# A change to a kernel

A Trainium2 kernel in raw Bass. Each change is traced through the code before it is run; then its result is given, and at the end why.

## The inputs

From the reference program:

~~~python
D_MODEL = 1024
BATCH = 1
SEQ = 256
DEPTH = 4
N_MIXERS = 3
HEAD_DIM = 64
RMS_EPS = 1e-6
NSA_HEADS = 16
NSA_GROUPS = 4
NSA_REP = NSA_HEADS // NSA_GROUPS
NSA_KV = NSA_GROUPS * HEAD_DIM
CMP_BLOCK = 32
CMP_STRIDE = 16
CMP_HIDDEN = 256
SLC_BLOCK = 64
SLC_TOPK = 16
WINDOW = 512
WIN_QBLOCK = 128
NSA_Q_CHUNK = 64
NSA_IN = NSA_HEADS * HEAD_DIM + 6 * NSA_KV + 3 * NSA_HEADS
NSA_SPLITS = [NSA_HEADS * HEAD_DIM + i * NSA_KV for i in range(7)]
MOBA_HEADS = 16
MOBA_BLOCK = 256
MOBA_TOPK = 3
MOBA_Q_CHUNK = 32
CONV_WIDTH = 3
D_FF = -(-8 * D_MODEL // (3 * 256)) * 256
DEPTH_2 = 2
MEM_LEN = 256
N_MIXERS_2 = 2
N_LAYERS_A = (DEPTH_2 + 1) // 2
N_LAYERS_B = DEPTH_2 // 2
MEM_HEADS = 4
MEM_HEAD_DIM = 128
MEM_W = MEM_HEADS * MEM_HEAD_DIM
CHUNK = 128
A_WIDTH = D_MODEL
A_GROUPS = 8
A_GROUP_DIM = A_WIDTH // A_GROUPS
MLA_HEADS = 8
Q_LORA = 512
KV_LORA = 256
NOPE_DIM = 128
ROPE_DIM = 64
V_DIM = 128
QK_DIM = NOPE_DIM + ROPE_DIM
ROPE_BASE = 10000.0
Q_BLOCK = 128
def setup_inputs(seed=0):
    out = dict(first_inputs(seed))
    for name, value in second_inputs(seed + 1).items():
        if name != "x":
            out[name + "_2"] = value
    return out
def setup_inputs(seed=0):
    import zlib
    import numpy as np
    out = dict(_drawn_inputs(seed))
    spreads = {}
    factors = {'mem_norm_g_2': 3.344,
     'mem_qn_g_2': 4.887,
     'mem_kn_g_2': 3.466,
     'a_ln_b_2': 2.711,
     'b_q_norm_g_2': 3.79,
     'b_qn_g_2': 3.256,
     'b_kn_g_2': 5.362,
     'moe_b_group_2': 3.065,
     'moe_b_expert_2': 3.12}
    for name, (base, spread) in spreads.items():
        noise = np.random.default_rng([zlib.crc32(name.encode()), seed]).standard_normal(out[name].shape)
        drawn = base * np.exp(spread * noise) if base else spread * noise
        out[name] = __import__('jax').numpy.asarray(drawn.astype(out[name].dtype))
    for name, factor in factors.items():
        out[name] = (out[name] * factor).astype(out[name].dtype)
    return out
~~~

## The kernel

This version passes the check below. Parts that the changes do not touch are left out, as marked.

~~~python
import math
from contextlib import ExitStack
import concourse.bass as bass
import numpy as np
from concourse import mybir
from concourse.alu_op_type import AluOpType as ALU
F32 = mybir.dt.float32
F32R = mybir.dt.float32r
BF16 = mybir.dt.bfloat16
I32 = mybir.dt.int32
ACT = mybir.ActivationFunctionType
AX = mybir.AxisListType.X
P = 128
T = 2
S = T * P
D = 1024
KD = D // P
PIECE = 2048
RING = 3
LOOKAHEAD = 2
FF = 256
SLOTS = 512
# ... lines 23 to 30 left out
MLA_H, NOPE, ROPE, VD = 8, 128, 64, 128
QK = NOPE + ROPE
N_GROUP, PER_GROUP = 4, 8
N_EXPERT = N_GROUP * PER_GROUP
WHOLE = 4
# ... lines 36 to 44 left out
        self.at = 0
# ... lines 46 to 76 left out
def build(nc, a, out):
    ctx = ExitStack()
    with ctx:
        def sb(name, shape, dt=F32):
            return ctx.enter_context(nc.sbuf_tensor(name, shape, dt))
        def sem(name):
            return ctx.enter_context(nc.semaphore(name))
        bank = [ctx.enter_context(nc.psum_tensor(f"bank{i}", [P, 512], F32)) for i in range(8)]
        raw = sb("raw", [P, RING, PIECE])
# ... lines 86 to 88 left out
        at_z = -(-nc.sbuf_base // 32) * 32
        z = sb("z", [P, T, 3072])
        side = sb("side", [P, T, 2048])
        o = z[:, :, 0:1536]
        at_x = -(-nc.sbuf_base // 32) * 32
        xh = sb("xh", [P, 12, S], F32R)
        xl = sb("xl", [P, 12, S], F32R)
        at_qT = -(-nc.sbuf_base // 32) * 32
        qT = sb("qT", [P, 8, S])
        at_kT = -(-nc.sbuf_base // 32) * 32
        kT = sb("kT", [P, 16, S])
# ... lines 100 to 107 stand in the diff
        row_l = over_tile("row_l", [P, T, KD, P], at_kT + 4 * T * D)
        more_probs = over_tile("more_probs", [P, 1024], at_x + 4 * 8 * S, F32)
        probT_slots = over_tile("probT_slots", [P, 1024], at_x + 4 * (12 + 8) * S, F32)
        strips_h = over_tile("strips_h", [P, 8, 2, STRIPS], at_kT)
        strips_l = over_tile("strips_l", [P, 8, 2, STRIPS], at_kT + 4 * 16 * STRIPS)
        rope_tmp = over_tile("rope_tmp", [P, 2 * S], at_x + 4 * 2 * S, F32)
        rope_odd = over_tile("rope_odd", [P, 4, S], at_x + 4 * 4 * S, F32)
        key_pairs = over_tile("key_pairs", [P, 2, NCMP + S], at_kT + 4 * 8 * S, F32)
# ... lines 116 to 175 left out
        hk = side[:, 0, FF:FF + P].rearrange("p (k c) -> p k c", k=2)
        hv = sb("hv", [P, 2, NSA_G, NSA_R, 32])
        vbd = mqT[:, :, :].rearrange("p g (r d) -> p g r d", r=NSA_R)
        pc = side[:, 1, 0:D].rearrange("p (t g r c) -> p t g r c", t=T, g=NSA_G, r=NSA_R)
        pcT = side[:, 1, D:2 * D].rearrange("p (t g s) -> p t g s", t=T, g=NSA_G)
        cs = side[:, 0, 512:1024].rearrange("p (t n c) -> p t n c", t=T, n=16)
        cm = sb("cm", [P, T, 16])
        cr = sb("cr", [P, T, 16])
# ... lines 184 to 190 stand in the diff
        larger = sb("larger", [P, N_EXPERT], BF16)
        unit_rows = sb("unit_rows", [P, 4, N_EXPERT])
        unit_cols = sb("unit_cols", [P, 4])
        same_tile = sb("same_tile", [P, N_EXPERT])
        expert_rows = sb("expert_rows", [P, 2, N_EXPERT])
        turns = sb("turns", [P, PER_TILE])
        unit_expert = sb("unit_expert", [P, 1], I32)
        cwa = sb("cwa", [P, T, WHOLE])
# ... lines 199 to 219 left out
        gN2 = sb("gN2", [P, 2, KD])
# ... lines 221 to 226 left out
        sinb = sb("sinb", [P, T, ROPE // 2])
        krr = sb("krr", [P, T, ROPE])
# ... lines 229 to 235 stand in the diff
        act_z_read = sem("act_z_read")
        dve_z_read = sem("dve_z_read")
# ... lines 238 to 332 left out
        whole_added = sem("whole_added")
# ... lines 334 to 336 left out
        slots_gathered = sem("slots_gathered")
        slot_heads = sem("slot_heads")
        slot_tails = sem("slot_tails")
# ... lines 340 to 346 left out
        slot_weights_copied = sem("slot_weights_copied")
        y_head = sem("y_head")
        y_tail = sem("y_tail")
        block = ctx.enter_context(nc.Block())
        def wait(eng, s, n):
            if not isinstance(n, int) or n > 0:
                eng.wait_ge(s, n)
        def flat(x, n=16):
            return x[:, 0:8, :].rearrange("p a b -> p (a b)")
# ... lines 356 to 363 left out
        def walk(e):
# ... lines 365 to 418 left out
            for i in range(2):
# ... lines 420 to 430 left out
                else:
# ... lines 432 to 440 left out
                    def pick(b, f):
# ... lines 442 to 468 left out
        def tile_of(n):
            return (n - WHOLE) // PER_TILE
        def tiles_of(n):
            return (0, 1) if n < WHOLE else (tile_of(n),)
        def jobs_before(n):
            return 2 * n if n < WHOLE else WHOLE + n
        def spot(n, s):
            return s if n < WHOLE else n % 2
        def gate_up_bank(n):
            return 4 if n else 2
        def gate_up_used(n):
            return 2 if n == 0 else 5 if n == 1 else 3 * n + 1
# ... lines 481 to 488 stand in the diff
            return bank[{"nsa": (7, 0, 1), "moba": (0, 1, 7), "mla": (7, 2, 3), "gmlp": (3, 2, 7)}[part][u % 3]]
        def probs(u):
# ... lines 491 to 508 left out
        def probT_in(eng, n):
            wait(eng, probT_copied, n + 1)
# ... lines 511 to 578 left out
        def flips_mla():
# ... lines 580 to 584 left out
            ropes = ([(s, d, m, 1.0) for s, d, m in flips_of_pairs(side, 1536, kT, 4, 8)]
                     + [(s, ((kT[:, 12 + 2 * f:14 + 2 * f, :], parity[:, 0:1]), (rope_odd[:, 2 * f:2 * f + 2, :], parity[:, 1:2])), m, None)
                        for f, (s, d, m) in enumerate(flips_of_pairs(q_rope, 0, kT, 4))])
            return keys + queries[0:1], queries[1:2], queries[2:4] + flips_memq(832, qkg[:, 1:2]) + ropes
        def flips_mixing():
            return [([side[:, 0, (4 * f + g) * P:(4 * f + g + 1) * P] for g in range(4)],
                     wsT[:, 4 * f:4 * f + 4, :], P, 1.0) for f in range(2)]
        width_of = []
        raw_slot = []
        def plan_moe(i):
# ... lines 595 to 601 stand in the diff
        def strip_spots(x, f):
            kind, g = f // 2, 2 * (f % 2)
            return [x[HD * s:HD * (s + 1), :, kind, NCMP * g:NCMP * (g + 2)].rearrange("p j (g c) -> p j g c", g=2) for s in range(2)]
# ... lines 605 to 610 left out
        nothing = lambda *x, **y: None
# ... lines 612 to 614 left out
        walk(plan | dict(gemm_in=plan_in, gemm_out=lambda w, K, **_: width_of.extend([PIECE] * (K // 2)),
                         glu=lambda units, *x, **_: width_of.extend([PIECE] * (3 * units)),
                         nsa_compress=lambda j: width_of.extend([PIECE] * 4), moe=plan_moe,
# ... lines 618 to 620 left out
                         mla=lambda w, chunk, dst, pick: plan_in(w, 8, 2, [chunk], dst)))
        raw_slot.extend(n % RING for n in range(len(raw_slot), len(width_of)))
# ... lines 623 to 629 stand in the diff
            def load(n, dsts, srcs):
                wait(sp, tail_made, raw_last[n] + 1)
                for dst, src in zip(dsts, srcs):
                    sp.dma_start(dst, src).then_inc(piece_loaded[raw_slot[n]], 16)
            def gemm_in(w, k0, K, chunks, dst, gelu=False, back=1, defer=False, between=None, pick=None, at={}):
# ... lines 635 to 657 left out
            def glu(units, up, down, loaded=None, between=nothing):
                def gate_up_piece(u, k0, slot):
                    to = raw[:, slot, :].rearrange("p (k g n) -> p k g n", k=4, g=2)
                    for w in range(2):
                        sp.dma_start(to[:, :, w, :], up(u, w, k0).rearrange("(k p) n -> p k n", p=P))\
                            .then_inc(piece_loaded[slot], 16)
                def down_piece(u, slot):
                    to = raw[:, slot, :].rearrange("p (k n) -> p k n", k=2)
                    for j in range(2):
                        sp.dma_start(to[:, j, :], down(u, j)).then_inc(piece_loaded[slot], 16)
                n = c.piece
                for i in range(2):
                    sp.wait_ge(tail_made, n + i - RING + 1)
# ... lines 671 to 674 left out
                with sp.Fori(1, units) as u:
                    m = 3 * u + (n - 3)
                    sp.wait_ge(tail_made, m - RING + 1)
                    gate_up_piece(u, 0, n % RING)
                    sp.wait_ge(tail_made, m - RING + 2)
                    gate_up_piece(u, 4, (n + 1) % RING)
                    sp.wait_ge(tail_made, m - RING + 3)
                    down_piece(u - 1, (n + 2) % RING)
                n += 3 * (units - 1)
                sp.wait_ge(tail_made, n - RING + 1)
# ... lines 685 to 720 left out
            def load_memory():
# ... lines 722 to 725 left out
                for dst, src in ((final_gain, a["norm_final"].rearrange("(o n) -> o n", o=1)),
                                 (ln_gain, a["a_ln_g_2"]), (ln_bias, a["a_ln_b_2"])):
                    sp.dma_start(dst, src.broadcast_to([P, D])).then_inc(wide_loaded, 16)
            def moe(i):
                expert = {0: 0}
                def gate_up_piece(n, half):
                    to = raw_at(c.piece).rearrange("p (w k n) -> p w k n", w=2, k=4)
                    rows = "(k p) n -> p k n" if n < WHOLE else "(p k) n -> p k n"
                    load(c.piece, [to[:, w, :, :] for w in range(2)],
                         [a[name][i, expert[n]].rearrange(rows, k=KD)[:, 4 * half:4 * half + 4, :]
                          for name in ("moe_w_gate_2", "moe_w_up_2")])
                    c.piece += 1
                def down_piece(n):
                    to = raw_at(c.piece).rearrange("p (j n) -> p j n", j=2)
                    load(c.piece, [to[:, j, :] for j in range(2)],
                         [a["moe_w_down_2"][i, expert[n], j * P:(j + 1) * P, :] for j in range(2)])
                    c.piece += 1
# ... lines 743 to 759 left out
            wait(sp, h_ready, c.h)
# ... lines 761 to 763 left out
        def _(pe):
# ... lines 765 to 785 left out
            def prep(src, K, gain, source, first=0):
# ... lines 787 to 801 left out
                for k0, n in fills_of(K, gain, first):
                    if source == "h":
                        pe.wait_ge(h_ready, c.h - (2 if k0 < 4 and c.halves else 0))
# ... lines 805 to 916 left out
            def glu(units, up, down, loaded=None, between=nothing):
                v0 = c.unit
                def gate_up_piece(k0, slot, first=4):
                    for kk in range(4):
                        if first == 2 and (kk % 2 == 0 or k0 + kk == 1):
                            pe.wait_ge(split_tail, c.splits(k0 + kk))
                        for t in range(T):
                            ins = three(bank[first + t][:, :], xh[:, k0 + kk, t * P:(t + 1) * P],
                                        xl[:, k0 + kk, t * P:(t + 1) * P],
                                        lambda r: r[:, slot, kk * 512:(kk + 1) * 512], k0 + kk == 0, k0 + kk == KD - 1)
                    ins.then_inc(piece_used, 1)
# ... lines 928 to 934 left out
                def down_piece(slot, first, final, beside=None):
                    k0 = 10 if final else 8
                    order = [(j, t, hf) for j in range(2) for t in range(T) for hf in range(2)]
                    if final:
                        order = [(j, t, hf) for hf in range(2) for t in range(T) for j in range(2)]
                    for i, (j, t, hf) in enumerate(order):
                        x0, x1 = xh[:, k0 + j, t * P:(t + 1) * P], xl[:, k0 + j, t * P:(t + 1) * P]
                        y = bank[2 * t + hf][:, :]
                        at = j * 1024 + hf * 512
                        nc.tensor.matmul(y, x0, head[:, slot, at:at + 512], start=first and j == 0,
                                         stop=False, skip_group_check=True)
                        nc.tensor.matmul(y, x0, tail[:, slot, at:at + 512], start=False,
                                         stop=False, skip_group_check=True)
                        ins = nc.tensor.matmul(y, x1, head[:, slot, at:at + 512], start=False,
                                               stop=final and j == 1, skip_group_check=True)
                        if final and j == 1 and i < 7:
                            ins.then_inc(output_ready, 1)
                        if beside and i == 3:
                            beside()
                    ins.then_inc(piece_used, 1)
# ... lines 955 to 992 left out
            def attend(part, jobs, beside={}):
                flips_copied()
                units = units_of(jobs)
                for i in range(len(units) + 3):
                    if i < len(units):
                        unit, u = units[i], c.job + i
                        s = score_bank(part, u)
                        wait(pe, prob_ready, 2 * (u - 2))
# ... lines 1001 to 1017 left out
                    if i >= 3:
                        unit, u = units[i - 3], c.job + i - 3
                        probT_in(pe, u)
                        wait(pe, o_ready, u)
# ... lines 1022 to 1247 left out
            def moe(i):
# ... lines 1249 to 1282 left out
                        .then_inc(bases_summed, 1)
                def spread_bases():
# ... lines 1285 to 1301 stand in the diff
                            ins = nc.tensor.transpose(bank[2 + s // 2][:, at:at + P], pick[:, t, s * P:(s + 1) * P].bitcast(F32),
                                                      ident[:, :])
                    ins.then_inc(pick_turned, 1)
                def weights_of_slots():
# ... lines 1306 to 1308 left out
                    for s in range(4):
                        for t in range(T):
                            for k, x in enumerate((pick[:, t, :], pick_two[t])):
# ... lines 1312 to 1315 left out
                def gate_up_piece(n, half, beside={}):
                    pe.wait_ge(tail_made, c.piece + 1)
# ... lines 1318 to 1329 stand in the diff
                            ins.then_inc(piece_used, 1)
                        if kk in beside:
                            beside[kk]()
                    c.piece += 1
# ... lines 1334 to 1338 left out
                def first_down(t, beside=None):
# ... lines 1340 to 1342 left out
                    for j in range(2):
                        x0, x1 = ah[:, j, t * P:(t + 1) * P], al[:, j, t * P:(t + 1) * P]
# ... lines 1345 to 1388 left out
                def down_piece(n, beside=None):
                    pe.wait_ge(gated_tail, 2 * v0 + jobs_before(n + 1))
                    pe.wait_ge(tail_made, c.piece + 1)
                    if n == WHOLE:
                        pe.wait_ge(whole_added, T * i + 1)
                    elif n == last_of(0) + 1:
                        pe.wait_ge(pick_copied, i + 1)
                    elif n == last_of(1) + 1:
                        pe.wait_ge(y_tail, y0 + 2)
                    elif n == last_of(2) + 1:
                        pe.wait_ge(y_tail, y0 + 4)
                    firsts = (0,) + tuple(last_of(s) + 1 for s in range(-1, 3))
                    lasts = tuple(last_of(s) for s in range(-1, 4))
                    r = c.piece % RING
                    for j in range(2):
                        for s in tiles_of(n):
                            b = spot(n, s)
                            x0, x1 = ah[:, j, b * P:(b + 1) * P], al[:, j, b * P:(b + 1) * P]
                            for hf in range(2):
                                y = bank[2 * (s % 2) + hf][:, :]
                                at = j * D + hf * 512
                                nc.tensor.matmul(y, x0, head[:, r, at:at + 512], start=(n in firsts and j == 0),
                                                 stop=False, skip_group_check=True)
                                nc.tensor.matmul(y, x0, tail[:, r, at:at + 512], start=False, stop=False,
                                                 skip_group_check=True)
                                ins = nc.tensor.matmul(y, x1, head[:, r, at:at + 512], start=False,
                                                       stop=(n in lasts and j == 1), skip_group_check=True)
                        if j == 0 and beside:
                            beside()
                    ins.then_inc(piece_used, 1)
                    c.piece += 1
                def scatter():
                    pe.wait_ge(y_tail, y0 + 6)
# ... lines 1422 to 1435 stand in the diff
                logits(0)
                gate_up_piece(0, 0, {0: lambda: logits(KD // 2), 1: scores})
                first_tiles({(0, 0): count_pairs, (0, 1): sum_ranks, (1, 1): sum_bases, (1, 2): lambda: flip_of(0)})
                first_down(0, turn_second)
                first_down(1)
# ... lines 1441 to 1461 stand in the diff
                c.h += 4
                c.halves = True
# ... lines 1464 to 1475 left out
        def _(act):
            c = Tally()
            def make_head(n, width):
                act.wait_ge(piece_loaded[raw_slot[n]], 32 * raw_turn[n])
                wait(act, piece_used, n - RING + 1)
                nc.scalar.activation(head[:, n % RING, 0:width], raw_at(n)[:, 0:width], ACT.Copy).then_inc(head_made, 1)
# ... lines 1482 to 1493 left out
            def setup():
# ... lines 1495 to 1500 left out
                nc.scalar.activation(gT[:, 0:EARLY], bank[0][:, 0:EARLY], ACT.Copy).then_inc(gains_ready, 1)
                act.wait_ge(gains_ready, 1)
            def late_setup():
                act.wait_ge(gains_banked, 2)
                nc.scalar.activation(gT[:, EARLY:124], bank[7][:, EARLY:124], ACT.Copy)
                nc.scalar.activation(rT[:, 0:88], bank[7][:, 128:216], ACT.Copy).then_inc(gains_ready, 1)
            def last_setup(n):
                act.wait_ge(small_loaded, 16 * 13)
                nc.scalar.activation(wrh, wr[:, :, :, :], ACT.Copy).then_inc(router_heads, 1)
                act.wait_ge(angles_ready, 1)
                nc.scalar.activation(sinb[:, :, :], ang[:, 0, :, :], ACT.Sin)
                nc.scalar.activation(cosb[:, :, :], ang[:, 0, :, :], ACT.Sin, scale=0.5).then_inc(sines_ready, 1)
            def prep(src, K, gain, source, first=0):
# ... lines 1514 to 1517 left out
                for k0, n in fills_of(K, gain, first):
# ... lines 1519 to 1524 left out
                    else:
                        for i in range(n):
                            g = gain + k0 + i
                            ins = nc.scalar.activation(xh[:, x + i, :], b[:, i * S:(i + 1) * S], ACT.Copy,
                                                       scale=gT[:, g:g + 1])
# ... lines 1530 to 1533 left out
                    if source == "x" and k0 == 2:
                        act.wait_ge(first_loaded, 16)
                        nc.scalar.activation(head[:, 0, 0:1024], raw[:, 0, 0:1024], ACT.Copy).then_inc(first_head, 1)
                if source == "x":
                    act.wait_ge(piece_loaded[0], 32)
                    nc.scalar.activation(head[:, 0, 1024:2048], raw[:, 0, 1024:2048], ACT.Copy).then_inc(head_made, 1)
                    make_head(1, width_of[1])
            def stats(src, width):
                wait(act, h_ready, c.h)
                for t in range(T):
                    n = T * c.norm + t
                    wait(act, squares, n - 1)
                    nc.scalar.activation(junk[:, t, 0:width], src(t), ACT.Square, accum_out=ss[:, n:n + 1]).then_inc(squares, 1)
                c.norm += 1
            def chunk_out(norm, chunk, dst, gelu):
# ... lines 1549 to 1552 left out
                for t in range(T if gelu else 1):
                    r = T * norm + t
                    y = dst(t, c0, width)
                    nc.scalar.activation(y, as_dst(bank[pair + t][:, 0:width], y), ACT.Gelu if gelu else ACT.Copy, scale=rstd[:, r:r + 1]).then_inc(act_z_read, 1)
# ... lines 1557 to 1590 left out
            def glu(units, up, down, loaded=None, between=nothing):
                v0 = c.unit
                r = T * (c.norm - 1)
                def silu(u, first=4):
                    for t in range(T):
                        nc.scalar.activation(sil[:, t, :], bank[first + t][:, 0:FF], ACT.Silu,
                                             scale=rstd[:, r + t:r + t + 1]).then_inc(silu_done, 1)
                def gated_heads(v, k0=8):
                    for t in range(T):
                        act.wait_ge(gatedT, 2 * v + (t + 1))
                        nc.scalar.activation(xh[:, k0:k0 + 2, t * P:(t + 1) * P],
                                             bank[6 + t][:, 0:2 * P].rearrange("p (j s) -> p j s", j=2),
                                             ACT.Copy).then_inc(gated_head, 1)
                def head_of(u, m):
                    act.wait_ge(piece_loaded[m % RING], 32 * u + 32 * (m // RING + 1))
                    act.wait_ge(piece_used, 3 * u + (m - RING + 1))
                    nc.scalar.activation(head[:, m % RING, :], raw[:, m % RING, :], ACT.Copy).then_inc(head_made, 1)
# ... lines 1608 to 1642 left out
            def attend(part, jobs, beside={}):
                units = units_of(jobs)
                for i in range(len(units) + 3):
                    if i < len(units):
                        unit, u = units[i], c.job + i
                        wait(act, probT_ready, u - 3)
                        for t, ((lo, hi), (at, to)) in enumerate(zip(spans(unit), key_spans(unit))):
                            n = 2 * u + t
                            act.wait_ge(max_ready, 2 * u + 2)
                            if unit[t]["scale"]:
                                act.wait_ge(head_rstd, unit[t]["scale"][2])
                            nc.scalar.activation(probs(u)[:, lo:hi], score_bank(part, u)[:, at:to], ACT.Exp,
                                                 scale=scale_of(unit[t], t) if unit[t]["scale"] else 1.0,
# ... lines 1656 to 1660 left out
                    if 2 <= i < len(units) + 2:
                        w = spans(units[i - 2])[1][1]
                        act.wait_ge(probT_ready, u + 1)
                        wait(act, pv_ready, u - 1)
                        nc.scalar.activation(probsT_of(u)[:, 0:w], bank[4 + u % 2][:, 0:w], ACT.Copy).then_inc(probT_copied, 1)
# ... lines 1666 to 1681 left out
            def nsa_compress(j):
# ... lines 1683 to 1685 left out
                nc.scalar.activation(position_row, bank[7][HD:HD + 1, :], ACT.Copy).then_inc(position_copied, 1)
            def nsa_gelu(j):
# ... lines 1688 to 1692 left out
                nc.scalar.activation(hidden_w, hidden_w, ACT.Exp, scale=-2.0 * math.sqrt(2.0 / math.pi)).then_inc(hidden_exp, 1)
# ... lines 1694 to 1716 left out
            def nsa(j, w, chunk, dst):
                act.wait_ge(act_z_read, c.act_z)
                act.wait_ge(dve_z_read, c.dve_z)
                nc.scalar.activation(gate[:, :, :], z[:, :, 2560:2608], ACT.Exp, scale=-1.0).then_inc(gate_exp, 1)
# ... lines 1721 to 1832 left out
                        12: deferred_step})
                step()
# ... lines 1835 to 1844 stand in the diff
                        b = spot(n, s)
                        r = rstd[:, n0 + s:n0 + s + 1] if n < WHOLE else cg[:, s, PER_TILE:PER_TILE + 1]
                        nc.scalar.activation(sil[:, b, :], bank[gate_up_bank(n) + b][:, 0:FF], ACT.Silu, scale=r)\
                            .then_inc(silu_done, 1)
                def first_silu(t):
# ... lines 1850 to 1853 left out
                    nc.scalar.activation(sil[:, t, :], bank[gate_up_bank(0) + t][:, 0:FF], ACT.Silu,
                                         scale=rstd[:, n0 + t:n0 + t + 1]).then_inc(silu_done, 1)
                def first_heads(t):
                    act.wait_ge(gatedT, 2 * v0 + t + 1)
                    nc.scalar.activation(ah[:, :, t * P:(t + 1) * P], bank[6 - t][:, 0:2 * P].rearrange("p (j s) -> p j s", j=2),
                                         ACT.Copy).then_inc(gated_head, 1)
                def gated_heads(n):
                    act.wait_ge(gatedT, 2 * v0 + jobs_before(n + 1))
                    if n < WHOLE:
                        nc.scalar.activation(ah[:, :, :], bank[6][:, :].rearrange("p (j s) -> p j s", j=2), ACT.Copy)\
                            .then_inc(gated_head, 2)
                    else:
                        b = spot(n, 0)
                        nc.scalar.activation(ah[:, :, b * P:(b + 1) * P],
                                             bank[6 + b][:, 0:2 * P].rearrange("p (j s) -> p j s", j=2),
                                             ACT.Copy).then_inc(gated_head, 1)
                def y_heads(s):
# ... lines 1871 to 1877 stand in the diff
                make_head(c0 + 2, PIECE)
                act.wait_ge(router_shifted, 2 * i + 1)
                nc.scalar.activation(rt[:, 1, :, 0:4], rt[:, 0, :, 0:4], ACT.Exp).then_inc(router_exp, 1)
                for t in range(T):
                    nc.scalar.activation(row_h[:, t, :, :], h[:, t, :].rearrange("q (p k) -> q k p", k=KD), ACT.Copy)\
# ... lines 1883 to 1891 left out
                make_head(c0 + 3, PIECE)
                make_head(c0 + 4, PIECE)
                make_head(c0 + 5, PIECE)
                act.wait_ge(weights_ready, i + 1)
                nc.scalar.activation(cwr[:, :, :, 0, :], cw[:, :, :, :], ACT.Copy).then_inc(weight_heads, 1)
                make_head(c0 + 6, PIECE)
# ... lines 1898 to 1930 stand in the diff
                c.unit += 18
                c.h += 4
# ... lines 1933 to 1941 left out
        def _(dve):
# ... lines 1943 to 1950 left out
            def make_tail(n, width):
                dve.wait_ge(head_made, n + 1)
                s = n % RING
                nc.vector.tensor_tensor(tail[:, s, 0:width], raw_at(n)[:, 0:width], head[:, s, 0:width].bitcast(F32),
                                        ALU.subtract).then_inc(tail_made, 1)
# ... lines 1956 to 2000 left out
            def prep(src, K, gain, source, first=0):
# ... lines 2002 to 2024 left out
                if source == "x":
                    dve.wait_ge(head_made, 1)
                    nc.vector.tensor_tensor(tail[:, 0, 1024:2048], raw[:, 0, 1024:2048], head[:, 0, 1024:2048].bitcast(F32),
                                            ALU.subtract).then_inc(tail_made, 1)
# ... lines 2029 to 2072 left out
            def early_tails(f, b):
                def run():
                    dve.wait_ge(split_head, c.split + 1)
                    nc.vector.tensor_tensor(xl[:, 2 * f:2 * f + 2, :], bank[b][:, :].rearrange("p (k s) -> p k s", k=2),
                                            xh[:, 2 * f:2 * f + 2, :].bitcast(F32), ALU.subtract).then_inc(split_tail, 1)
# ... lines 2078 to 2088 left out
            def glu(units, up, down, loaded=None, between=nothing):
# ... lines 2090 to 2097 left out
                def gated_tails(v, k0=8):
                    for t in range(T):
                        dve.wait_ge(gated_head, 2 * v + (t + 1))
                        x = xh[:, k0:k0 + 2, t * P:(t + 1) * P].bitcast(F32)
                        nc.vector.tensor_tensor(xl[:, k0:k0 + 2, t * P:(t + 1) * P],
                                                bank[6 + t][:, 0:2 * P].rearrange("p (j s) -> p j s", j=2), x,
                                                ALU.subtract).then_inc(gated_tail, 1)
# ... lines 2105 to 2143 left out
            def attend(part, jobs, beside={}):
                units = units_of(jobs)
                for i in range(len(units) + 3):
# ... lines 2147 to 2151 left out
                    if i < len(units):
# ... lines 2153 to 2164 left out
                        if unit[0]["scale"]:
                            link(ins)
                            dve.wait_ge(head_rstd, unit[0]["scale"][2])
# ... lines 2168 to 2324 left out
            def conv(half):
# ... lines 2326 to 2331 left out
                for f in range(2 * half, 2 * half + 2):
# ... lines 2333 to 2335 left out
                    nc.vector.tensor_tensor(xl[:, x:x + 2, :], y, xh[:, x:x + 2, :].bitcast(F32),
                                            ALU.subtract).then_inc(split_tail, 1)
# ... lines 2338 to 2390 left out
            def turn(src, x, g, n, t1, t2):
                hw = ROPE // 2
                link(nc.vector.tensor_tensor(x, src, g.unsqueeze(1).unsqueeze(1).broadcast_to([P, T, n, ROPE]), ALU.mult))
                x1, x2 = x[:, :, :, 0:hw], x[:, :, :, hw:ROPE]
# ... lines 2395 to 2459 left out
            def moe(i):
# ... lines 2461 to 2469 left out
                def row_tail(t):
                    dve.wait_ge(row_heads, T * i + t + 1)
                    nc.vector.tensor_tensor(row_l[:, t, :, :], h[:, t, :].rearrange("q (p k) -> q k p", k=KD),
                                            row_h[:, t, :, :].bitcast(F32), ALU.subtract).then_inc(row_tails, 1)
# ... lines 2474 to 2584 left out
                def weigh_slots():
# ... lines 2586 to 2591 left out
                    nc.vector.tensor_tensor(cw[:, 1, :, :], cw[:, 1, :, :], cw[:, 0, :, :], ALU.subtract).then_inc(weights_ready, 1)
# ... lines 2593 to 2596 left out
                def sum_weights():
                    dve.wait_ge(slot_weights, i + 1)
                    nc.vector.tensor_reduce(cg[:, :, :].unsqueeze(3),
                                            bank[7][:, 0:8 * (PER_TILE + 1)].rearrange("p (s a n) -> p s n a", s=4, a=2),
                                            AX, ALU.add).then_inc(slot_weights_copied, 1)
                def first_gate(t):
                    dve.wait_ge(silu_done, 2 * v0 + t + 1)
                    nc.vector.scalar_tensor_tensor(actb[:, t, :], bank[gate_up_bank(0) + t][:, FF:2 * FF], cwa[:, t, 0:1],
                                                   sil[:, t, :], ALU.mult, ALU.mult).then_inc(gated, 1)
                def first_tail(t):
# ... lines 2607 to 2616 stand in the diff
                        w = cwa[:, s, n:n + 1] if n < WHOLE else cg[:, s, (n - WHOLE) % PER_TILE:(n - WHOLE) % PER_TILE + 1]
                        dve.wait_ge(silu_done, 2 * v0 + jobs_before(n) + m + 1)
                        nc.vector.scalar_tensor_tensor(actb[:, b, :], bank[gate_up_bank(n) + b][:, FF:2 * FF], w,
                                                       sil[:, b, :], ALU.mult, ALU.mult).then_inc(gated, 1)
                def gated_tails(n):
                    dve.wait_ge(gated_head, 2 * v0 + jobs_before(n + 1))
                    if n < WHOLE:
                        nc.vector.tensor_tensor(al[:, :, :], bank[6][:, :].rearrange("p (j s) -> p j s", j=2),
                                                ah[:, :, :].bitcast(F32), ALU.subtract).then_inc(gated_tail, 2)
                    else:
                        b = spot(n, 0)
                        x = ah[:, :, b * P:(b + 1) * P].bitcast(F32)
                        nc.vector.tensor_tensor(al[:, :, b * P:(b + 1) * P],
                                                bank[6 + b][:, 0:2 * P].rearrange("p (j s) -> p j s", j=2), x,
                                                ALU.subtract).then_inc(gated_tail, 1)
                def add_whole(t):
                    dve.wait_ge(piece_used, c0 + 3 * (WHOLE - 1) + 5)
                    for hf in range(2):
                        x = h[:, t, hf * 512:(hf + 1) * 512]
                        ins = nc.vector.tensor_tensor(x, x, bank[2 * t + hf][:, :], ALU.add)
                    ins.then_inc(whole_added, 1)
                def y_tails(s):
# ... lines 2639 to 2646 stand in the diff
                top_two()
                weigh_sums()
                compare_counts()
# ... lines 2650 to 2652 left out
                make_tail(c0 + 2, PIECE)
# ... lines 2654 to 2663 left out
                make_tail(c0 + 5, PIECE)
                split_weights()
                row_tail(0)
                gate_jobs(1)
                sum_weights()
                make_tail(c0 + 6, PIECE)
# ... lines 2670 to 2688 stand in the diff
                        gated_tails(n)
# ... lines 2690 to 2698 stand in the diff
                c.unit += 18
                for hf in range(2):
# ... lines 2701 to 2715 left out
        def _(pool):
# ... lines 2717 to 2722 left out
            def setup():
# ... lines 2724 to 2736 left out
                pool.dma_start(gN2[:, :, :], a["norm2_g_2"].rearrange("i (p k) -> p i k", k=KD)).then_inc(small_loaded, 16)
# ... lines 2738 to 2830 left out
            def nsa_hidden(j):
                pool.wait_ge(hidden_done, j + 1)
                nc.gpsimd.memset(side[:, 1, 0:D], 0.0).then_inc(probs_padded, 1)
# ... lines 2834 to 2886 left out
~~~

## The check

Each version is built for the chip and then run in the instruction-level simulator with its race detector on. The run must end, and the outputs must be finite and agree with the reference within bounds. A version can fail by a data race, a semaphore race, a deadlock, NaN or inf, wrong values, a read of memory that it has not written, or a refusal by the build. The simulator fills memory that was never written with NaN and refuses most reads of bytes that still belong to an earlier tile.

## Change 1, to the kernel above

~~~diff
--- before.py
+++ after.py
@@ -100,8 +100,8 @@
         q_odd = {"nsa": kT[:, 0:8, :], "moba": kT[:, 8:16, :]}
         def over_tile(name, shape, at, dt=F32R):
             return nc.alloc_sbuf_tensor_at(name, shape, dt, offset=at)
-        slot_xh = over_tile("slot_xh", [P, KD, SLOTS], at_z)
-        slot_xl = over_tile("slot_xl", [P, KD, SLOTS], at_z + 4 * KD * SLOTS)
+        slot_xh = over_tile("slot_xh", [P, 2, KD, P], at_z)
+        slot_xl = over_tile("slot_xl", [P, 2, KD, P], at_z + 4 * 2 * D)
         pick = over_tile("pick", [P, T, SLOTS], at_qT)
         pickT = over_tile("pickT", [P, SLOTS // P, S], at_qT + 4 * T * SLOTS)
         row_h = over_tile("row_h", [P, T, KD, P], at_kT)
@@ -184,7 +184,7 @@
         comb = sb("comb", [P, T, N_EXPERT])
         slot_of = mqT[:, 0:2, :].rearrange("p a b -> p (a b)")
         lgT = mqT[:, 2, :]
-        raw_extra = side[:, 1, :]
+        raw_extra = [z[:, 1, 1024:3072], side[:, 0, :], side[:, 1, :]]
         upper = sb("upper", [P, P], BF16)
         ones = sb("ones", [P, P], BF16)
         hotb = sb("hotb", [P, T, N_EXPERT], BF16)
@@ -229,7 +229,7 @@
         first_loaded = sem("first_loaded")
         first_head = sem("first_head")
         first_tail = sem("first_tail")
-        piece_loaded = [sem(f"piece_loaded{i}") for i in range(RING + 1)]
+        piece_loaded = [sem(f"piece_loaded{i}") for i in range(RING + 3)]
         head_made = sem("head_made")
         tail_made = sem("tail_made")
         piece_used = sem("piece_used")
@@ -481,8 +481,16 @@
         def last_of(s):
             return WHOLE + PER_TILE * (s + 1) - 1
         def rows_of(x, y, s):
-            return (x[:, s, :, :].rearrange("p k n -> p (k n)") if s < 2
-                    else flat(y)[:, (s - 2) * D:(s - 1) * D])
+            return (x, y)[s // 2][:, s % 2, :, :].rearrange("p k n -> p (k n)")
+        def slot_x(s, k):
+            return [x[:, s, k, :] for x in (slot_xh, slot_xl)] if s < 2 else \
+                [x[:, k, (s - 2) * P:(s - 1) * P] for x in (xh, xl)]
+        def slots_in(g, k, x, y):
+            return y[:, k, :].rearrange("p (s n) -> p s n", s=2) if g else x[:, :, k, :]
+        def gather_bank(g, k):
+            return bank[2 + k // 2 % 2 if g else 7][:, k % 2 * S:(k % 2 + 1) * S]
+        def gathered(g, k):
+            return KD * g + k + 1
         def acc(t, hf):
             return bank[(4, 0)[hf] + t]
         def score_bank(part, u):
@@ -595,7 +603,7 @@
             c0 = len(width_of)
             raw_slot.extend(n % RING for n in range(len(raw_slot), c0 + 3))
             width_of.extend([PIECE] * (3 * N_EXPERT))
-            raw_slot.extend((c0 + n % 4 - 1) % RING if n % 4 else RING for n in range(3 * N_EXPERT - 3))
+            raw_slot.extend((c0 + n) % RING if n % 6 < 3 else n % 6 for n in range(3, 3 * N_EXPERT))
         def plan_in(w, k0, K, chunks, dst, gelu=False, back=1, defer=False, between=None, pick=None, at={}):
             kp = min(K, 4)
             width_of.extend(kp * width for _, width in chunks for _ in range(0, K, kp))
@@ -623,7 +631,7 @@
         raw_turn = [raw_slot[:n + 1].count(raw_slot[n]) for n in range(len(raw_slot))]
         raw_last = [max([m for m in range(n) if raw_slot[m] == raw_slot[n]], default=-1) for n in range(len(raw_slot))]
         def raw_at(n):
-            return raw[:, raw_slot[n], :] if raw_slot[n] < RING else raw_extra
+            return raw[:, raw_slot[n], :] if raw_slot[n] < RING else raw_extra[raw_slot[n] - RING]
         @block.sync
         def _(sp):
             c = Tally()
@@ -1285,17 +1293,23 @@
                     pe.wait_ge(bases_ready, i + 1)
                     nc.tensor.matmul(bank[7][:, 320:352], base_rows, unit_hot, start=True, stop=True)
                     nc.tensor.matmul(bank[7][:, 352:384], turn_rows, unit_hot, start=True, stop=True).then_inc(bases_spread, 1)
-                def gather(k):
+                def gather(g, k0):
                     pe.wait_ge(picked, i + 1)
                     pe.wait_ge(row_tails, T * (i + 1))
-                    wait(pe, slot_tails, KD * i + k)
                     pe.wait_ge(slot_weights_copied, i + 1)
-                    for t in range(T):
-                        nc.tensor.matmul(bank[7][:, :], row_h[:, t, k, :], pick[:, t, :], start=(t == 0), stop=False)
-                        ins = nc.tensor.matmul(bank[7][:, :], row_l[:, t, k, :], pick[:, t, :], start=False, stop=(t == T - 1))
+                    if g:
+                        pe.wait_ge(whole_added, T * (i + 1))
+                    wait(pe, slot_tails, 2 * KD * i + KD * g + k0 - (2 if g and k0 else 0))
+                    for k in (k0, k0 + 1):
+                        y = gather_bank(g, k)
+                        for t in range(T):
+                            x = pick[:, t, g * S:(g + 1) * S]
+                            nc.tensor.matmul(y, row_h[:, t, k, :], x, start=(t == 0), stop=False)
+                            ins = nc.tensor.matmul(y, row_l[:, t, k, :], x, start=False, stop=(t == T - 1))
                     ins.then_inc(slots_gathered, 1)
                 def turn_pick():
                     pe.wait_ge(whole_added, T * (i + 1))
+                    pe.wait_ge(slot_tails, 2 * KD * (i + 1))
                     for s in range(4):
                         for t in range(T):
                             at = (s % 2) * S + t * P
@@ -1318,12 +1332,12 @@
                     r = c.piece % RING
                     for kk in range(4):
                         k = 4 * half + kk
-                        if n == WHOLE:
-                            pe.wait_ge(slot_tails, KD * i + k + 1)
+                        if n in (WHOLE, last_of(1) + 1):
+                            pe.wait_ge(slot_tails, 2 * KD * i + gathered(tile_of(n) // 2, k))
                         for s in tiles_of(n):
-                            x0, x1 = (xh, xl) if n < WHOLE else (slot_xh, slot_xl)
+                            x0, x1 = [x[:, k, s * P:(s + 1) * P] for x in (xh, xl)] if n < WHOLE else slot_x(s, k)
                             ins = three(bank[gate_up_bank(n) + spot(n, s)][:, :].rearrange("p (w n) -> p w n", w=2),
-                                        x0[:, k, s * P:(s + 1) * P], x1[:, k, s * P:(s + 1) * P],
+                                        x0, x1,
                                         lambda x: x[:, r, :].rearrange("p (w k n) -> p k w n", w=2, k=4)[:, kk],
                                         k == 0, k == KD - 1)
                         if kk == 3:
@@ -1422,14 +1436,14 @@
                     for s in range(3):
                         for hf in range(2):
                             for t in range(T):
-                                for m, (x, y) in enumerate(((row_h, xh), (row_l, xl))):
+                                for m, (x, y) in enumerate(((slot_xh, row_h), (slot_xl, row_l))):
                                     nc.tensor.matmul(acc(t, hf)[:, :], pickT[:, s, t * P:(t + 1) * P],
                                                      rows_of(x, y, s)[:, hf * 512:(hf + 1) * 512],
                                                      start=(s == 0 and m == 0), stop=False)
                     for hf in range(2):
                         pe.wait_ge(y_tail, y0 + 7 + hf)
                         for t in range(T):
-                            for m, (x, y) in enumerate(((row_h, xh), (row_l, xl))):
+                            for m, (x, y) in enumerate(((slot_xh, row_h), (slot_xl, row_l))):
                                 ins = nc.tensor.matmul(acc(t, hf)[:, :], pickT[:, 3, t * P:(t + 1) * P],
                                                        rows_of(x, y, 3)[:, hf * 512:(hf + 1) * 512], start=False, stop=(m == 1))
                             ins.then_inc(output_ready, 1)
@@ -1441,21 +1455,21 @@
                 for n in range(1, N_EXPERT):
                     if n > 1:
                         pe.wait_ge(gated, 2 * v0 + jobs_before(n if n <= WHOLE else n - 1))
-                    gate_up_piece(n, 0, {1: lambda: gather(3)} if n == 3 else {})
+                    gate_up_piece(n, 0)
                     if n > 1:
                         flip(n - 1)
                     if n in (2, 3):
-                        gather(4 * (n - 2))
-                    gate_up_piece(n, 1, {1: lambda: gather(4 * (n - 2) + 1)} if n in (2, 3) else {})
+                        gather(0, 4 * (n - 2))
+                    elif WHOLE + 3 <= n < WHOLE + 7:
+                        gather(1, 2 * (n - WHOLE - 3))
+                    gate_up_piece(n, 1)
                     if n == 1:
                         weights_of_slots()
-                    if n == last_of(0) - 2:
+                    if n == last_of(0) + 1:
                         turn_pick()
                     if n > 1:
-                        down_piece(n - 1, (lambda: gather(4 * (n - 2) + 2)) if n in (2, 3) else
+                        down_piece(n - 1, (lambda: gather(0, 4 * (n - 2) + 2)) if n in (2, 3) else
                                    (lambda: flip(n)) if n == N_EXPERT - 1 else None)
-                    if n == 3:
-                        gather(7)
                 down_piece(N_EXPERT - 1)
                 scatter()
                 c.unit += 18
@@ -1835,10 +1849,11 @@
             def moe(i):
                 v0, c0 = c.unit, c.piece
                 n0 = T * (c.norm - 1)
-                def slot_head(k):
-                    act.wait_ge(slots_gathered, KD * i + k + 1)
-                    nc.scalar.activation(slot_xh[:, k, :], bank[7][:, :], ACT.Copy, scale=gN2[:, i, k:k + 1])\
-                        .then_inc(slot_heads, 1)
+                def slot_heads_of(g, k0):
+                    act.wait_ge(slots_gathered, KD * i + KD // 2 * g + k0 // 2 + 1)
+                    for k in (k0, k0 + 1):
+                        nc.scalar.activation(slots_in(g, k, slot_xh, xh), gather_bank(g, k).rearrange("p (s n) -> p s n", s=2), ACT.Copy,
+                                             scale=gN2[:, i, k:k + 1]).then_inc(slot_heads, 1)
                 def silu(n):
                     act.wait_ge(piece_used, c0 + gate_up_used(n))
                     for s in tiles_of(n):
@@ -1871,7 +1886,7 @@
                     last = last_of(s)
                     act.wait_ge(piece_used, c0 + 3 * last + 5 if last < N_EXPERT - 1 else c0 + 3 * N_EXPERT)
                     for hf in range(2):
-                        nc.scalar.activation(rows_of(row_h, xh, s)[:, hf * 512:(hf + 1) * 512],
+                        nc.scalar.activation(rows_of(slot_xh, row_h, s)[:, hf * 512:(hf + 1) * 512],
                                              bank[2 * (s % 2) + hf][:, :], ACT.Copy).then_inc(y_head, 1)
                 act.wait_ge(router_sums, i + 1)
                 nc.scalar.activation(lgT[0:72, :], bank[0][0:72, 0:S], ACT.Copy).then_inc(router_copied, 1)
@@ -1898,33 +1913,29 @@
                 silu(1)
                 for n in range(2, N_EXPERT):
                     make_head(c0 + 3 * n + 1, PIECE)
-                    if n == 3:
-                        slot_head(3)
-                    elif n == last_of(0) - 1:
+                    if n - 2 >= WHOLE and tile_of(n - 2) < tile_of(n - 1):
+                        y_heads(tile_of(n - 2))
+                    gated_heads(n - 1)
+                    if n in (2, 3):
+                        slot_heads_of(0, 4 * (n - 2))
+                    elif WHOLE + 3 <= n < WHOLE + 7:
+                        slot_heads_of(1, 2 * (n - WHOLE - 3))
+                    make_head(c0 + 3 * n + 2, PIECE)
+                    if n == WHOLE:
+                        act.wait_ge(slot_weights_copied, i + 1)
+                    silu(n)
+                    if n == last_of(0) + 1:
                         act.wait_ge(pick_turned, i + 1)
                         for s in range(2):
                             ins = nc.scalar.activation(pickT[:, 2 * s:2 * s + 2, :],
                                                        bank[2 + s][:, :].rearrange("p (s n) -> p s n", s=2), ACT.Copy)
                         ins.then_inc(pick_copied, 1)
-                    elif n - 2 >= WHOLE and tile_of(n - 2) < tile_of(n - 1):
-                        y_heads(tile_of(n - 2))
-                    gated_heads(n - 1)
-                    if n in (2, 3):
-                        slot_head(4 * (n - 2))
-                    make_head(c0 + 3 * n + 2, PIECE)
-                    if n in (2, 3):
-                        slot_head(4 * (n - 2) + 1)
-                    elif n == WHOLE:
-                        act.wait_ge(slot_weights_copied, i + 1)
-                    silu(n)
                     if n == N_EXPERT - 1:
                         gated_heads(n)
                     if c0 + 3 * n + 3 < len(width_of):
                         make_head(c0 + 3 * n + 3, width_of[c0 + 3 * n + 3])
                     if n in (2, 3):
-                        slot_head(4 * (n - 2) + 2)
-                    if n == 3:
-                        slot_head(7)
+                        slot_heads_of(0, 4 * (n - 2) + 2)
                 c.piece = c0 + 3 * N_EXPERT - 1
                 step()
                 y_heads(3)
@@ -2607,10 +2618,12 @@
                     dve.wait_ge(gated_head, 2 * v0 + t + 1)
                     nc.vector.tensor_tensor(al[:, :, t * P:(t + 1) * P], bank[6 - t][:, 0:2 * P].rearrange("p (j s) -> p j s", j=2),
                                             ah[:, :, t * P:(t + 1) * P].bitcast(F32), ALU.subtract).then_inc(gated_tail, 1)
-                def slot_tail(k):
-                    dve.wait_ge(slot_heads, KD * i + k + 1)
-                    nc.vector.scalar_tensor_tensor(slot_xl[:, k, :], bank[7][:, :], gN2[:, i, k:k + 1],
-                                                   slot_xh[:, k, :].bitcast(F32), ALU.mult, ALU.subtract).then_inc(slot_tails, 1)
+                def slot_tails_of(g, k0):
+                    for k in (k0, k0 + 1):
+                        dve.wait_ge(slot_heads, 2 * KD * i + gathered(g, k))
+                        nc.vector.scalar_tensor_tensor(slots_in(g, k, slot_xl, xl), gather_bank(g, k).rearrange("p (s n) -> p s n", s=2),
+                                                       gN2[:, i, k:k + 1], slots_in(g, k, slot_xh, xh).bitcast(F32),
+                                                       ALU.mult, ALU.subtract).then_inc(slot_tails, 1)
                 def gate_jobs(n):
                     for m, s in enumerate(tiles_of(n)):
                         b = spot(n, s)
@@ -2639,8 +2652,8 @@
                     for hf in range(2):
                         dve.wait_ge(y_head, 8 * i + 2 * s + hf + 1)
                         at = slice(hf * 512, (hf + 1) * 512)
-                        nc.vector.tensor_tensor(rows_of(row_l, xl, s)[:, at], bank[2 * (s % 2) + hf][:, :],
-                                                rows_of(row_h, xh, s)[:, at].bitcast(F32), ALU.subtract).then_inc(y_tail, 1)
+                        nc.vector.tensor_tensor(rows_of(slot_xl, row_l, s)[:, at], bank[2 * (s % 2) + hf][:, :],
+                                                rows_of(slot_xh, row_h, s)[:, at].bitcast(F32), ALU.subtract).then_inc(y_tail, 1)
                 unit_columns()
                 choose_group()
                 own_logits()
@@ -2670,19 +2683,17 @@
                 row_tail(1)
                 for n in range(2, N_EXPERT):
                     make_tail(c0 + 3 * n + 1, PIECE)
-                    if n == 3:
-                        slot_tail(3)
-                    elif n in (WHOLE + 1, WHOLE + 2):
+                    if n in (WHOLE + 1, WHOLE + 2):
                         add_whole(n - WHOLE - 1)
                     elif n - 2 >= WHOLE and tile_of(n - 2) < tile_of(n - 1):
                         y_tails(tile_of(n - 2))
                     gated_tails(n - 1)
                     if n in (2, 3):
-                        slot_tail(4 * (n - 2))
+                        slot_tails_of(0, 4 * (n - 2))
+                    elif WHOLE + 3 <= n < WHOLE + 7:
+                        slot_tails_of(1, 2 * (n - WHOLE - 3))
                     make_tail(c0 + 3 * n + 2, PIECE)
-                    if n in (2, 3):
-                        slot_tail(4 * (n - 2) + 1)
-                    elif n == WHOLE:
+                    if n == WHOLE:
                         dve.wait_ge(slot_weights_copied, i + 1)
                     gate_jobs(n)
                     if n == N_EXPERT - 1:
@@ -2690,9 +2701,7 @@
                     if c0 + 3 * n + 3 < len(width_of):
                         make_tail(c0 + 3 * n + 3, width_of[c0 + 3 * n + 3])
                     if n in (2, 3):
-                        slot_tail(4 * (n - 2) + 2)
-                    if n == 3:
-                        slot_tail(7)
+                        slot_tails_of(0, 4 * (n - 2) + 2)
                 c.piece = c0 + 3 * N_EXPERT - 1
                 step()
                 y_tails(3)
~~~

### Trace

1. Hunks in order.
 - `slot_xh`/`slot_xl` shrink to `[P, 2, KD, P]` over `z`.
 - `raw_extra` becomes three buffers in `z` and `side`; `piece_loaded` grows from 4 to 6 semaphores.
 - `rows_of` is rewritten; `slot_x`, `slots_in`, `gather_bank`, `gathered` are new.
 - `raw_slot` and `raw_at` use six slots.
 - PE: `gather(g, k0)` does two k per call, in bank 7 (g=0) or 2/3 (g=1); `turn_pick` gains a wait and moves to n=11; `gate_up_piece` gets new operands and waits; `scatter` gets new row sources; loop calls move.
 - ACT: `slot_heads_of`, `y_heads` rows, the pickT copy moves.
 - DVE: `slot_tails_of`, `y_tails` rows, loop calls move.

2. Bytes. `slot_xh` is 2·8·128·4 = 8192 bytes, and `slot_xl` starts at `at_z + 4 * 2 * D` = +8192 and ends at +16384. `z[:, 1, 1024:3072]` starts at 4·(3072+1024) = 16384 and ends at 24576. The three are disjoint. `side[:, 0, :]` was previously under `slot_xl` (32768 bytes from `at_z`) and is now free of it.

3. Raw slots. `range(3, 96)` yields 93 entries, as before. n=3,4,5 go to slots 3,4,5; n=6,7,8 to three distinct ring slots; n=95 to slot 5. `raw_turn` and `raw_last` are computed from the list, and `load` waits `tail_made` of the last holder, so each semaphore has one 32-count load in flight. Could the first load into `z` hit mixer data? Expert 1's number is not in `expert = {0: 0}`; where it is obtained lies in lines 743-759, left out. The printed lines show no conflict.

4. Constants. `WHOLE`=4 and four tiles over 28 experts give 7 per tile: tile 0 is n=4..10, tile 1 is 11..17, tile 2 is 18..24, tile 3 is 25..31. `slot_tails` rises 16 per moe and `slots_gathered` 8.

5. Gather counts. g=0 runs k0=0,2 at n=2 and 4,6 at n=3, waiting for tails 0,2,4,6 (+16i). ACT waits `KD * i + 4g + k0 // 2 + 1` = 1,2,3,4. g=1 runs at n=7..10 with k0=0,2,4,6, waiting for tails 8,8,10,12, and ACT waits 5..8. Banks go 2,3,2,3; k0=4 reuses bank 2 after tail 10, which covers k=0,1. Every PE rewrite is ordered after the old readers.

6. Does `start=(t == 0)` of k0+1 spoil k0 in the same bank? By the Trainium skill's PSUM page a first matmul clears bits, not data, and k0's group is already finished. The values stand.

7. Deadlock question at n=2. PE: gate half, `flip(1)`, `gather(0, 0)`, gate half, then `gather(0, 2)` inside `down_piece(1)` with tails ≥ 2. ACT gives heads for k0=0 after `gated_heads(1)`, and DVE gives tails after `gated_tails(1)`; both precede what they need from the later PE work. ACT's `make_head(c0 + 9)` needs `piece_used` 7, met by gate 2. No cycle. At n=7 the `whole_added` wait is met by `add_whole` at n=5 and 6.

8. Banks 2/3. `add_whole(1)` reads them before `gather(1, …)`. `turn_pick` at n=11 waits all 16 tails, then writes them; `down_piece(11)`, called at n=12, waits `pick_copied`. ACT copies after `silu(11)`, whose matmuls PE issues before `turn_pick`. Closed.

9. Bank 7 is a flip bank for odd n≥5 (`bank[6 + b]`). `gate_up_piece(4)` waits tails through k=7 first, so no overlap.

10. Reuse of xh. g=1 writes `xh[:, k, :]` after `whole_added`, hence after experts 0..3 used it. Tiles 2 and 3 read through `slot_x`; n=18 waits 8·(2//2)+k+1 = 9..16. Y rows: s=0,1 overwrite `slot_xh[:, s]` after that tile's `piece_used`, s=2,3 go to `row_h` after the last gather at n=10. `scatter` reads the same pairs.

11. Now two engines inside one gather bank. ACT: `for k in (k0, k0 + 1): nc.scalar.activation(…, gather_bank(g, k)…).then_inc(slot_heads, 1)`. DVE: `dve.wait_ge(slot_heads, 2 * KD * i + gathered(g, k))`, then reads `gather_bank(g, k)`. For i=0, g=0, k0=0, DVE's first wait is for 1. ACT's first instruction completes and raises it to 1; ACT then reads bank 7 columns 256:512 for k=1, while DVE is free to read bank 7 columns 0:256 for k=0. Is ACT's k=1 read ordered with DVE's k=0 tail? Its only prior wait is `slots_gathered` ≥ 1, taken once before both k; DVE raises `slot_tails` but ACT never waits on it here. No ordering exists.

12. Is it a conflict, since both only read and the columns differ? The skill's PSUM page says ScalarE and VectorE may not access one bank × quadrant at once, reads against reads included, and that disjoint columns still collide. Both cover all 128 partitions. The code elsewhere keeps to that: `y_heads`/`y_tails` take a separate bank per hf, `gated_heads` in the glu a bank per t, and `attend` has ACT wait for `2 * u + 2` maxima before its first Exp. The removed `slot_head`/`slot_tail` issued one whole-bank read each, with the next head behind another gather that waited for the tail.

13. The pattern repeats for every pair: bank 7 at n=2,3 and banks 2,3 at n=7..10. DVE may arrive late on some calls, but nothing printed forces that; on the first pair DVE sits on this wait once its `gated_tails(1)` is finished.

14. Weighing. Space, slot turns, tail counts, start flags and reuse of xh, slots and rows all close. The `z` load timing rests on unseen lines. The open fault is the ACT/DVE access to one PSUM bank, first met at n=2 of the first moe. The forecast is a PSUM bank conflict reported as a race; the doubt is whether the detector counts two reads.

Verdict before the run: it fails with a data race (chance of passing: 27 in 100).

### Result

The version failed with a data race.

~~~text
PsumBankConflict: PSUM bank conflict (core 0): DVE READ(bank7) and the earlier Activation READ(bank7) both use PSUM bank 7, partitions 0-31, and nothing orders them: the earlier instruction is Activation instruction #945 and engine DVE is only synchronized with Activation instructions through #944.
Prior Instruction I-14735 : ACT Activation out=[dt.float32r@slot_xh_49_set+128:[[2048, 128], [1024, 2], [1, 128]]] in=[dt.float32@bank7_set+256:[[512, 128], [1, 256]], 0, dt.float32@gN2_set+1:[[16, 128], [1, 1]], 0] func=ActivationFunctionType.Copy  update:S[slot_heads]++1
Current Instruction I-18199 : DVE TensorScalarPtr wait:S[slot_heads]>=1 out=[dt.float32r@slot_xl_50_set:[[2048, 128], [1024, 2], [1, 128]]] in=[dt.float32@bank7_set:[[512, 128], [1, 256]], dt.float32@gN2_set:[[16, 128], [1, 1]], dt.float32@slot_xh_49_set:[[2048, 128], [1024, 2], [1, 128]]] op0=AluOpType.mult reverse0=False op1=AluOpType.subtract reverse1=False apply_transpose=False is_tensor_scalar_addr=False is_scalar_tensor_tensor=True is_tensor_tensor_scan=False negate_second_output=False  update:S[slot_tails]++1
~~~

## Trying a fix

Step 11 found this. I-14735 is Activation's k=1 head, reading `bank7` from +256; I-18199 is DVE's k=0 tail, released by `slot_heads`>=1 while Activation #945 is open. DVE must wait for the pair's second head; that one wait also covers banks 2 and 3.

~~~diff
--- before.py
+++ after.py
@@ -2621,5 +2621,5 @@
                 def slot_tails_of(g, k0):
                     for k in (k0, k0 + 1):
-                        dve.wait_ge(slot_heads, 2 * KD * i + gathered(g, k))
+                        dve.wait_ge(slot_heads, 2 * KD * i + gathered(g, k0 + 1))
                         nc.vector.scalar_tensor_tensor(slots_in(g, k, slot_xl, xl), gather_bank(g, k).rearrange("p (s n) -> p s n", s=2),
                                                        gN2[:, i, k:k + 1], slots_in(g, k, slot_xh, xh).bitcast(F32),
~~~

Each pair's tails now start after both heads: counts 2, 4, 6, 8, then 10 to 16. The next gather into the same bank still waits for these tails, so Activation cannot return early. Activation waits for no tail between its two heads, so no cycle arises. The remaining risk is a second fault the first one hid, mainly loads into `z` and `side` or an unseen user of `xh`. A pass is more likely than not. Chance of passing: 77 in 100.

The patched version passed the check.

The run confirms that one wait on the pair's second head ends the conflict; the patched version was not run on a chip. The patch cures the fault: both DVE reads now follow both Activation reads of the bank. It gives up only the overlap of the first tail with the second head, which was the fault itself, and keeps the whole change. That banks 2 and 3 needed the same cure was never reported by a run.

## Why change 1 failed

The deciding rule is on the Trainium skill's PSUM page: two engines may not use one bank and quadrant at once, and reads and disjoint columns are no exception. Before the change each gather filled bank 7 for a single k, so the wait for that k's head covered Activation's only read of it. A run on a chip would be harmed too whenever the reads overlap: that page measured `PSUM_COLLISION` and wrong data for ScalarE and VectorE reads.

The trace in hindsight. The verdict was right, and steps 11 and 12 decided it; both hold. The result settles step 14's doubt: the checker does count two reads. Step 13's claim for banks 2 and 3 was not reported, since the run stopped at bank 7; the patched version orders those pairs as well. Step 3 rested on left-out lines about expert numbers and the `z` load. The patched version keeps the six raw slots and the new row sources and raised no further fault in the simulator, so the `z` load left open in step 3 caused none there.

To carry over. When two engines use one PSUM bank in the same 32-partition quadrant, check that each access by one engine is ordered against each access by the other, even where both only read and the columns differ. A wait for the producer of one's own columns is not enough while the other engine has a later access to that bank and quadrant. Either that later access is waited for as well, as in the patch, or it must itself wait.
